# A change to a kernel

A Trainium2 kernel in raw Bass for eight cores. Each change is traced through the code before it is run; then its result is given, and at the end why.

## The inputs

From the reference program:

~~~python
D_MODEL = 1024
BATCH = 8
SEQ = 2048
DEPTH = 1
N_HEADS_A = 8
HEAD_DIM_A = 64
V_DIM_A = 2 * HEAD_DIM_A
QK_WIDTH = N_HEADS_A * 2 * HEAD_DIM_A
ATTN_WIDTH = N_HEADS_A * V_DIM_A
Q_BLOCK = 128
N_GROUPS_B = 8
CHUNK = 128
GMLP_WIDTH = 1024
GROUP_DIM_B = GMLP_WIDTH // N_GROUPS_B
N_BUCKETS = 32
MAX_DISTANCE = 128
D_FF = 2816
N_SUBLAYERS = 3
N_BRANCHES = 2
EPS = 1e-6
COL_Q = 0
COL_K = COL_Q + QK_WIDTH
COL_V = COL_K + QK_WIDTH
COL_U = COL_V + ATTN_WIDTH
COL_GV = COL_U + GMLP_WIDTH
COL_GATE = COL_GV + GMLP_WIDTH
IN_COLS = COL_GATE + N_BRANCHES * D_MODEL
kernel_name = "hybrid_diffattn_gmlp_macaron_adaln"
def setup_inputs(seed: int = 0) -> dict:
    key = jax.random.key(seed)
    ks = jax.random.split(key, 32)
    f32 = jnp.float32
    L, D = DEPTH, D_MODEL
    def nrm(k, shape, fan_in):
        return jax.random.normal(k, shape, f32) * (fan_in ** -0.5)
    def gain(k, shape):
        return 1.0 + 0.05 * jax.random.normal(k, shape, f32)
    return {
        "x": jax.random.normal(ks[0], (BATCH, SEQ, D), f32),
        "c": jax.random.normal(ks[1], (BATCH, D), f32),
        "w_ada": nrm(ks[2], (L, D, N_SUBLAYERS * 3 * D), D) * 0.5,
        "b_ada": 0.02 * jax.random.normal(ks[3], (L, N_SUBLAYERS * 3 * D), f32),
        "w_ffn1_gate": nrm(ks[4], (L, D, D_FF), D),
        "w_ffn1_up": nrm(ks[5], (L, D, D_FF), D),
        "w_ffn1_down": nrm(ks[6], (L, D_FF, D), D_FF),
        "w_in": nrm(ks[7], (L, D, IN_COLS), D),
        "q_norm_g": gain(ks[8], (L, HEAD_DIM_A)),
        "k_norm_g": gain(ks[9], (L, HEAD_DIM_A)),
        "lam_q1": 0.1 * jax.random.normal(ks[10], (L, HEAD_DIM_A), f32),
        "lam_k1": 0.1 * jax.random.normal(ks[11], (L, HEAD_DIM_A), f32),
        "lam_q2": 0.1 * jax.random.normal(ks[12], (L, HEAD_DIM_A), f32),
        "lam_k2": 0.1 * jax.random.normal(ks[13], (L, HEAD_DIM_A), f32),
        "subln_g": gain(ks[14], (L, V_DIM_A)),
        "rel_bias_table": 0.5 * jax.random.normal(ks[15], (N_BUCKETS, N_HEADS_A), f32),
        "gmlp_ln_g": gain(ks[16], (L, GMLP_WIDTH)),
        "gmlp_ln_b": 0.02 * jax.random.normal(ks[17], (L, GMLP_WIDTH), f32),
        "w_spatial": nrm(ks[18], (L, N_GROUPS_B, CHUNK, CHUNK), CHUNK),
        "b_spatial": 1.0 + 0.05 * jax.random.normal(ks[19], (L, N_GROUPS_B, CHUNK), f32),
        "w_a_proj": nrm(ks[20], (L, ATTN_WIDTH, D), ATTN_WIDTH),
        "w_b_proj": nrm(ks[21], (L, GMLP_WIDTH, D), GMLP_WIDTH),
        "w_o": nrm(ks[22], (L, D, D), D),
        "w_ffn2_gate": nrm(ks[23], (L, D, D_FF), D),
        "w_ffn2_up": nrm(ks[24], (L, D, D_FF), D),
        "w_ffn2_down": nrm(ks[25], (L, D_FF, D), D_FF),
    }
~~~

## The kernel

This version passes the check below. Parts that the changes do not touch are left out, as marked.

~~~python
import math
import numpy as np
from contextlib import ExitStack
import concourse.bass as bass
import concourse.mybir as mybir
from concourse.bass_utils import run_bass_kernel_spmd
F32 = mybir.dt.float32
BF16 = mybir.dt.bfloat16
U8 = mybir.dt.uint8
AF = mybir.ActivationFunctionType
ALU = mybir.AluOpType
D = 1024
S = 2048
DFF = 2816
NCH = 8
NT = 4
TB = 512
H = 8
EPS = 1e-6
COL_Q, COL_K, COL_V, COL_U, COL_GV, COL_GATE = 0, 1024, 2048, 3072, 4096, 5120
SLOT = 6144
NSLOT = 3
NFG = 11
LAM_INIT = 0.8 - 0.6 * math.exp(-0.3 * 0)
A_BADA = 0
A_GQ = 72
A_GK = 73
A_GSUB = 74
A_LAM = 75
A_ID = A_LAM + 256
A_GSB = A_ID + 128
NA = A_GSB + 128
B_TRI = 0
B_WST = 128
B_LNG = B_WST + 1024
B_LNB = B_LNG + 8
B_BS = B_LNB + 8
NB = B_BS + 1024
def _pk(W, c0, c1):
    n = c1 - c0
    return np.ascontiguousarray(W[:, c0:c1].reshape(8, 128, n).transpose(1, 0, 2).reshape(128, 8 * n))
Q_PLAN = {3: [("u", 0), ("b", 2), ("a", 0), ("a", 2)],
# ... lines 43 to 46 left out
def slice_list():
    order = [("ada", k) for k in range(18)] + [("ffn1", g) for g in range(NFG)]
    order += [(k, i) for k in ("u", "gv") for i in range(2)] + [("b", i) for i in range(4)]
    order += [("att", h) for h in range(H)] + [("a", i) for i in range(4)] + [("wo", i) for i in range(2)]
    return order + [("ffn2", g) for g in range(NFG)]
def slice_size(kind):
    return {"ada": 4096, "ffn1": 6144, "ffn2": 6144, "att": 3072}.get(kind, 4096)
def build_wblob(inp):
    w_ada = inp["w_ada"][0]
    w_in = inp["w_in"][0]
    parts = []
    for kind, i in slice_list():
        if kind == "ada":
            a = _pk(w_ada, 512 * i, 512 * i + 512)
        elif kind in ("ffn1", "ffn2"):
            if kind == "ffn1":
                Wg, Wu, Wd = inp["w_ffn1_gate"][0], inp["w_ffn1_up"][0], inp["w_ffn1_down"][0]
            else:
                Wg, Wu, Wd = inp["w_ffn2_gate"][0], inp["w_ffn2_up"][0], inp["w_ffn2_down"][0]
            wd = Wd[256 * i:256 * i + 256, :].reshape(2, 128, 1024).transpose(1, 0, 2).reshape(128, 2048)
            a = np.concatenate([_pk(Wg, 256 * i, 256 * i + 256), _pk(Wu, 256 * i, 256 * i + 256), wd], axis=1)
        elif kind == "att":
            a = np.concatenate([_pk(w_in, COL_Q + 128 * i, COL_Q + 128 * i + 128),
                                _pk(w_in, COL_K + 128 * i, COL_K + 128 * i + 128),
# ... lines 71 to 84 left out
        parts.append(a.astype(np.float32, copy=False))
    return np.ascontiguousarray(np.concatenate(parts, axis=1))
def rel_bucket_np(n):
    n = np.asarray(n)
    max_exact = 16
    nf = np.maximum(n, 1).astype(np.float32)
    large = max_exact + (np.log(nf / np.float32(max_exact)) / np.float32(math.log(128 / max_exact))
                         * np.float32(32 - max_exact)).astype(np.int32)
    large = np.minimum(large, 31)
    return np.where(n < max_exact, n, large)
def build_consts(inp):
    cA = np.zeros((128, NA), np.float32)
    cA[:, A_BADA:A_BADA + 72] = inp["b_ada"][0].reshape(72, 128).T
    cA[:, A_GQ] = np.tile(inp["q_norm_g"][0], 2)
    cA[:, A_GK] = np.tile(inp["k_norm_g"][0], 2)
# ... lines 100 to 119 left out
def slice_offsets():
    offs, o = {}, 0
    for key in slice_list():
        offs[key] = o
        o += slice_size(key[0])
    return offs, o
B_UNITS = [(i, T, dd) for i0 in (0, 2) for T in range(4) for i in (i0, i0 + 1) for dd in range(2)]
Q_ORDER = (7, 0, 6, 1, 5, 2, 4, 3)
UNITS = (("q", 3), ("k", 0), ("k", 1), ("k", 2), ("k", 3), ("q", 0), ("q", 2), ("q", 1))
UNIT_RANK = {("q", 3): 1, ("q", 0): 2, ("q", 2): 3, ("q", 1): 4, ("k", 0): 1, ("k", 1): 2, ("k", 2): 3, ("k", 3): 4}
MM_TURNS = (0, 8, 9, 16, 18, 24, 27, 32)
NRM_TURNS = (4, 14, 16, 22, 24, 29, 32, 36)
V_TURNS = (4, 14, 22, 29)
T0 = -20
LAG_T = 6
def attention_steps():
    return [(h, Qb, jp) for h in range(H) for Qb in Q_ORDER
            for jp in [Qb] + [Qb - 1] * (Qb > 0) + list(range(Qb - 1))]
def attention_fill():
    fill = {}
    first = {"nrm": [T0 + 2 * u + 3 for u in range(8)], "mm": [T0 + 2 * u for u in range(8)],
             "v": [T0 + 1 + 4 * u for u in range(4)]}
    later = {"nrm": NRM_TURNS, "mm": MM_TURNS, "v": V_TURNS}
    for kind in ("nrm", "mm", "v"):
        for h in range(H):
            for u, t in enumerate(later[kind] if h else first[kind]):
                fill.setdefault(36 * max(h - 1, 0) + t, []).append((kind, h, u))
    for n, t in enumerate(MM_TURNS):
        fill.setdefault(36 * (H - 1) + t, []).append(("ag", n, 0))
    return fill
def ring_table(order, banks):
    bank, before = {}, {}
    for n, key in enumerate(order):
        bank[key] = banks[n % len(banks)]
        before[key] = order[n - len(banks)] if n >= len(banks) else None
    return bank, before
def ffn1_steps():
    out = []
    for N in range(4):
# ... lines 159 to 165 left out
    out += [("ada", 4), ("ada", 5)]
    halves = [("D", i, p) for i in range(44) for p in range(2)]
    at = 0
    def down():
        nonlocal at
        key = halves[at]
        out.append(key)
        at += 1
        i, p = key[1:]
        if p == 1 and 7 <= i <= 40 and (i - 7) % 3 == 0:
            out.append(("ada", 6 + (i - 7) // 3))
        out.extend({(40, 1): [("sq", 4, 0, 8)], (41, 0): [("sum", 4), ("rs", 4)],
                    (42, 1): [("mod", 5, 0, 4)]}.get((i, p), []))
    down()
    down()
    for i in range(4, 44):
        out.append(("G", i, 0))
        down()
        if i < 8:
            down()
# ... lines 186 to 196 left out
def ffn2_steps():
    out = [("sq", 11, 0, 8), ("G", 0, 0), ("mod", 10, 0, 2), ("G", 0, 1), ("sum", 11), ("rs", 11), ("mod", 10, 2, 4)]
    after = {("G", 1, 0): [("mod", 10, 4, 6)], ("G", 1, 1): [("mod", 10, 6, 8)], ("G", 2, 0): [("mod", 11, 0, 3)],
             ("G", 2, 1): [("mod", 11, 3, 6)], ("D", 1, 1): [("mod", 11, 6, 8)]}
    for i in range(44):
        for p in range(2):
            for key in [("G", i + 1, p)] * (i < 43) + [("D", i, p)]:
                out += [key] + after.get(key, [])
    return out
def ffn_banks(steps):
    ring = []
    for key in steps:
        if key[0] == "D":
            ring += [("down", key[1], 4 * key[2] + d) for d in range(4)]
        elif key[0] in ("sum", "ada"):
            ring.append(key)
    return ring_table(ring, (4, 5, 6, 7))
def gmlp_steps():
    out = []
    after = {0: [("sq", 6, 0, 3)], 1: [("sq", 6, 3, 6)], 2: [("sq", 6, 6, 8), ("mod", 5, 4, 5)],
             3: [("mod", 5, 5, 6), ("sum", 6), ("rs", 6)], 4: [("mod", 5, 6, 7)],
             5: [("mod", 5, 7, 8), ("sq", 7, 0, 2)], 6: [("sq", 7, 2, 4)], 7: [("sq", 7, 4, 6)], 8: [("sq", 7, 6, 8)],
             9: [("sum", 7), ("rs", 7)], 11: [("mod", 7, 0, 1)], 12: [("mod", 7, 1, 2)],
             13: [("mod", 7, 2, 4), ("mask",)], 14: [("mod", 7, 4, 5)], 15: [("mod", 7, 5, 6)]}
# ... lines 221 to 252 left out
def last_steps(NS):
    out = []
    for n in range(8):
        out.append(("turn", NS + n))
        if n % 2 == 0:
            out.append(("ag", 8 + n // 2))
    for n in range(32):
        out.append(("ay", n))
        if 8 <= n < 28:
            out.append(("ag", n + 4))
    return out
def build_program():
# ... lines 265 to 267 left out
    NS = len(steps)
# ... lines 269 to 278 left out
    F_STEPS = (ffn1_steps(), ffn2_steps())
    G_STEPS = gmlp_steps()
    A_STEPS = last_steps(NS)
    fbank, fbefore = zip(*(ffn_banks(s) for s in F_STEPS))
    ubank, ubefore = ring_table([k for k in G_STEPS if k[0] in ("u", "b")], (0, 1))
    pbank, pbefore = ring_table(p_order, (6, 7))
    fixes = []
    nfix = 0
    for h, Qb, jp in steps:
        nfix += 2 if jp == Qb else 1 if jp == Qb - 1 else 0
        fixes.append(nfix)
    xT_d = nc.dram_tensor("xT", [D, S], F32, kind="ExternalInput").ap()
    cv_d = nc.dram_tensor("cv", [128, 8], F32, kind="ExternalInput").ap()
    cA_d = nc.dram_tensor("cA", [128, NA], F32, kind="ExternalInput").ap()
    cB_d = nc.dram_tensor("cB", [128, NB], F32, kind="ExternalInput").ap()
    cC_d = nc.dram_tensor("cC", [32, 264], F32, kind="ExternalInput").ap()
    wb_d = nc.dram_tensor("wblob", [128, WTOT], F32, kind="ExternalInput").ap()
    out_d = nc.dram_tensor("outT", [D, S], F32, kind="ExternalOutput").ap()
    scr_h = nc.dram_tensor("ebscr", [8, 384], BF16, kind="Internal")
    xs_d = nc.dram_tensor("xspill", [NT, 128, 8 * TB], F32, kind="Internal").ap()
    xT_v = xT_d.rearrange("(c p) t -> p c t", p=128)
    out_v = out_d.rearrange("(c p) t -> p c t", p=128)
    with ExitStack() as st:
        def sem(name):
            return st.enter_context(nc.semaphore(name))
        ARENA = 212000
        arena = st.enter_context(nc.sbuf_tensor("arena", [128, ARENA], U8))
        psum = st.enter_context(nc.psum_tensor("psum", [128, 8, 512], F32))
        def view(off, dtype, n):
            nb = n * (4 if dtype == F32 else 2)
            assert off % 4 == 0 and off + nb <= ARENA, (off, nb)
            return arena[:, off:off + nb].bitcast(dtype)
        class Room:
            def __init__(self, at, end):
                self.at, self.end = at, end
            def take(self, dtype, n):
                v = view(self.at, dtype, n)
                self.at += ((n * (4 if dtype == F32 else 2) + 3) // 4) * 4
                assert self.at <= self.end, (self.at, self.end)
                return v
        X_OFF, H_OFF, W_OFF = 0, 65536, 98304
        C_OFF = W_OFF + 36864
        P_OFF = C_OFF + 9216
        U_OFF = P_OFF + 32768
        xb = [view(X_OFF + T * 16384, F32, 8 * TB).rearrange("p (c t) -> p c t", c=8) for T in range(NT)]
        hb = [view(H_OFF + T * 8192, BF16, 8 * TB).rearrange("p (c t) -> p c t", c=8) for T in range(NT)]
        def h_tok(kc, t0, n):
            return hb[t0 // TB][:, kc, t0 % TB:t0 % TB + n]
# ... lines 327 to 329 left out
        ada_w = [view((H_OFF if k < 4 else P_OFF) + 8192 * (k % 4), BF16, 4096) for k in range(18)]
        q_place = {key: (s, n) for s, keys in Q_PLAN.items() for n, key in enumerate(keys)}
        room = Room(C_OFF, P_OFF)
        cA = room.take(F32, NA)
        modT = room.take(F32, 72)
        der = room.take(F32, 48)
        cvs = room.take(F32, 8)
        sc_bf = room.take(BF16, 8)
        ones_b = room.take(BF16, 128)
        bo_b = room.take(BF16, 128)
        idb = room.take(BF16, 128)
        gsb = room.take(F32, 128)
        EB2 = room.take(BF16, 2048).rearrange("p (h q) -> p h q", h=8)
        lamw = room.take(F32, 16)
        gqk = room.take(F32, 1)
        half_neg = room.take(F32, 1)
        room = Room(U_OFF + 24576, ARENA)
        cC = room.take(F32, 264)
        ebrow = room.take(BF16, 384)
        lamtmp = room.take(F32, 128)
        lv = cA[:, A_LAM:A_LAM + 256]
        neg_lam = lamw[:, 4:5]
        gq = cA[:, A_GQ:A_GQ + 1]
        gk = cA[:, A_GK:A_GK + 1]
        g1h = der[:, 40:48]
        class FfnRoom:
            def __init__(self, at):
                r = Room(at, at + 32768)
                self.sq = [r.take(BF16, TB) for _ in range(8)]
                self.tmp = [r.take(F32, TB) for _ in range(2)]
                self.rs = [r.take(F32, TB) for _ in range(4)]
                self.sg = [r.take(F32, TB) for _ in range(2)]
                self.hid = [r.take(BF16, 2 * TB).rearrange("p (j t) -> p j t", j=2) for _ in range(4)]
        fr = [FfnRoom(U_OFF), FfnRoom(P_OFF)]
        norm_room = [fr[0], fr[0], fr[1]]
        norm_sh = [modT[:, 0:8], modT[:, 24:32], modT[:, 48:56]]
        norm_sc = [der[:, 0:8], der[:, 16:24], der[:, 24:32]]
        ffn_hg = [der[:, 8:16], der[:, 32:40]]
        bufA = view(P_OFF, BF16, 8 * S).rearrange("p (c t) -> p c t", c=8)
        gu = bufA
        mbuf = view(U_OFF, BF16, 8 * S).rearrange("p (c t) -> p c t", c=8)
        tbr = [view(U_OFF + 32768, F32, TB), view(W_OFF + 32768, F32, TB), view(W_OFF + 34816, F32, TB)]
        room = Room(X_OFF, X_OFF + 32768)
        cBs = room.take(F32, NB)
# ... lines 374 to 383 left out
        room = Room(X_OFF, H_OFF)
        qTs = [room.take(BF16, S) for _ in range(2)]
        kTs = [room.take(BF16, S) for _ in range(2)]
        VW = 130
# ... lines 388 to 396 left out
        room.at = max(room.at, X_OFF + 49280)
# ... lines 398 to 400 left out
        room = Room(t_end, H_OFF)
# ... lines 402 to 406 left out
        s_adaw = [sem("ada_slot_loaded%d" % i) for i in range(8)]
# ... lines 408 to 410 left out
        s_set = sem("constants_set")
        s_lam = sem("lambda_steps")
        s_lexp = sem("lambda_exps")
        s_silc = sem("silu_of_c")
        s_ebm = sem("bias_row_mm")
        s_ebx = sem("bias_row_exp")
        s_ebw = sem("bias_row_stored")
        s_eb = sem("bias_tile_loaded")
        s_ada = sem("ada_mm")
        s_mod = sem("mod_added")
        s_der = sem("mod_derived")
        s_sq = sem("norm_squares")
        s_sum = sem("norm_sums")
        s_ln = sem("norm_logs")
        s_rs = sem("norm_rs")
        s_nt = sem("first_norm_scaled")
        s_h1 = sem("first_h_written")
        s_nx = sem("norm_scaled")
        s_h = sem("h_written")
# ... lines 430 to 492 left out
        def q_loaded(key):
            slot, n = q_place[key]
            return s_wq[slot], 16 * (n + 1)
        def q_slot(key):
            return qslot[q_place[key][0]]
        def f_slot(f, g):
            return (g + 2 * f) % 3
        def f_loaded(f, g):
            return s_wf[f_slot(f, g)], 16 * ((0, (4, 4, 3)[f_slot(f, g)])[f] + g // 3 + 1)
        def w8(ap, n):
            return ap.rearrange("p (k n) -> p k n", k=n)
        def norm_index(N):
            return N - 4 if N < 6 else N - 5
        def h_ready(T):
            return (s_h6, 8) if T == 2 else (s_h, 8 * norm_index(4 + T) + 8)
        def qk_done(n):
            h, u = divmod(n, 8)
            what, T = UNITS[u]
            return (s_qn if what == "q" else s_kn), 4 * h + UNIT_RANK[UNITS[u]]
        def sp_program(sp):
            sp.dma_start(out=cA[:], in_=cA_d).then_inc(s_const, 16)
            sp.dma_start(out=cvs[:], in_=cv_d).then_inc(s_const, 16)
            sp.dma_start(out=cC[0:32, :], in_=cC_d).then_inc(s_const, 16)
            sp.wait_ge(s_ebx, 1)
            sp.dma_start(out=scr_h.ap(), in_=ebrow[0:8, :]).then_inc(s_ebw, 16)
            sp.wait_ge(s_ebw, 16)
            sp.wait_ge(s_adaw[5], 16)
            for k in range(128):
                sp.dma_start(out=EB2[k:k + 1, :, :],
                             in_=bass.AP(scr_h, 127 - k, [[0, 1], [384, 8], [1, 256]])).then_inc(s_eb, 16)
            for T in range(NT):
                sp.wait_ge(s_res[0], 8 * (40 + T) + 8)
                sp.dma_start(out=xs_d[T], in_=view(X_OFF + T * 16384, F32, 8 * TB)).then_inc(s_xs[T], 16)
            sp.wait_ge(s_nx, 16)
            sp.wait_ge(s_sq, 48)
            sp.wait_ge(s_xs[0], 16)
            sp.wait_ge(s_xs[1], 16)
            sp.dma_start(out=cBs[:], in_=cB_d).then_inc(s_cB, 16)
            sp.wait_ge(s_a, 64)
            sp.wait_ge(s_my, 8)
            for T in range(NT):
                sp.wait_ge(s_xs[T], 16)
                if T == 3:
                    sp.wait_ge(s_m, 32)
                sp.dma_start(out=view(X_OFF + T * 16384, F32, 8 * TB), in_=xs_d[T]).then_inc(s_xr[T], 16)
            for T in range(NT):
                for d in range(NCH):
                    sp.wait_ge(s_res[1], 8 * (40 + T) + d + 1)
                    sp.dma_start(out=out_v[:, d, T * TB:(T + 1) * TB], in_=xb[T][:, d, :]).then_inc(s_out, 16)
            sp.wait_ge(s_out, 16 * 32)
        def pool_x(pool, T):
            pool.dma_start(out=xb[T], in_=xT_v[:, :, T * TB:(T + 1) * TB]).then_inc(s_x[T], 16)
        def pool_ada(pool, k):
            if k >= 8:
                pool.wait_ge(s_ada, k - 3)
            pool.dma_start(out=ada_w[k][:], in_=wb_d[:, offs[("ada", k)]:offs[("ada", k)] + 4096]).then_inc(s_adaw[k % 8], 16)
        def pool_ffn(pool, f, g):
            o = offs[(("ffn1", "ffn2")[f], g)]
            sl, sm = fslot[f_slot(f, g)], s_wf[f_slot(f, g)]
            if (f, g) == (0, 0):
                pool.dma_start(out=sl[:, 0:4096], in_=wb_d[:, o:o + 4096]).then_inc(sm, 16)
                return
            if g >= 3:
                pool.wait_ge(s_down[f], 32 * (g - 2))
            pool.dma_start(out=sl[:], in_=wb_d[:, o:o + 6144]).then_inc(sm, 16)
        def pool_q(pool, key):
            n = slice_size(key[0])
            pool.dma_start(out=q_slot(key)[:, 0:n], in_=wb_d[:, offs[key]:offs[key] + n]).then_inc(q_loaded(key)[0], 16)
        def pool_norm(pool, N):
            k, T = divmod(N, 4)
            ro = norm_room[k]
            pool.wait_ge(s_rs, N + 1)
            for c in range(NCH):
                n = 8 * norm_index(N) + c
                if n >= 2:
                    pool.wait_ge(s_h, n - 1)
                pool.tensor_tensor(ro.tmp[n % 2][:], xb[T][:, c, :], ro.rs[N % 4][:], ALU.mult).then_inc(s_nx, 1)
        def pool_ln(pool, tt):
            sta = stb[tt % 3]
            pool.wait_ge(s_ba, tt + 1)
            if tt == 0:
                pool.wait_ge(s_set, 6)
            if tt >= 3:
                pool.wait_ge(s_vn, tt - 2)
            pool.tensor_scalar(sta[:, 14:15], sta[:, 13:14], EPS, None, ALU.add).then_inc(s_le, 1)
            pool.wait_ge(s_le, tt + 1)
            pool.tensor_tensor(sta[:, 15:16], sta[:, 14:15], half_neg[:, 0:1], ALU.pow).then_inc(s_lr, 1)
            pool.wait_ge(s_lr, tt + 1)
            pool.tensor_scalar(sta[:, 16:17], sta[:, 12:13], sta[:, 15:16], -1.0, ALU.mult, ALU.mult).then_inc(s_lb, 1)
        def pool_turn(pool, t):
            if t >= 0 and t % 36 == 0 and 2 <= t // 36 + 2 < H:
# ... lines 584 to 598 left out
        def pool_program(pool):
# ... lines 600 to 604 left out
            o = offs[("ffn1", 0)]
            pool.dma_start(out=fslot[0][:, 4096:6144], in_=wb_d[:, o + 4096:o + 6144]).then_inc(s_wd0, 16)
            pool_ada(pool, 4)
            pool_ada(pool, 5)
            pool_ffn(pool, 0, 1)
            pool_ada(pool, 6)
            pool_ffn(pool, 0, 2)
            pool_ada(pool, 7)
            for g in range(3, NFG):
                pool_ffn(pool, 0, g)
                pool_ada(pool, g + 5)
            pool_ada(pool, 16)
            pool_ada(pool, 17)
            pool.wait_ge(s_down[0], 32 * 9)
            pool_q(pool, ("u", 0))
            pool.wait_ge(s_down[0], 32 * 10)
            pool_q(pool, ("u", 1))
            pool_norm(pool, 4)
            pool_norm(pool, 5)
            pool.wait_ge(s_down[0], 32 * 11)
            pool_q(pool, ("gv", 0))
            pool_q(pool, ("gv", 1))
# ... lines 627 to 675 left out
        def pe_norm(pe, N, bank):
            ro = norm_room[N // 4]
            for c in range(NCH):
                pe.wait_ge(s_sq, 8 * N + c + 1)
                mm = pe.matmul(psum[:, bank, :], ones_b[:], ro.sq[c][:], start=(c == 0), stop=(c == NCH - 1))
            mm.then_inc(s_sum, 1)
        def pe_ring_free(pe, f, key):
# ... lines 683 to 690 left out
            elif old[0] == "ada":
                pe.wait_ge(s_mod, old[1] + 1)
            else:
                pe.wait_ge(s_ln, old[1] + 1)
        def pe_ada(pe, k):
            key = ("ada", k)
            w = w8(ada_w[k][:], 8)
            bank = fbank[0][key]
            pe.wait_ge(s_adaw[k % 8], 16 * (k // 8 + 1))
            if k == 0:
                pe.wait_ge(s_silc, 1)
            pe_ring_free(pe, 0, key)
            for sub in range(4):
                for kc in range(NCH):
                    mm = pe.matmul(psum[:, bank, sub:sub + 1], w[:, kc, sub * 128:(sub + 1) * 128],
                                   sc_bf[:, kc:kc + 1], start=(kc == 0), stop=(kc == NCH - 1))
            mm.then_inc(s_ada, 1)
        def pe_gate_up(pe, f, i, j):
            g, T = divmod(i, 4)
# ... lines 710 to 745 left out
        def pe_ffn(pe, f):
            for key in F_STEPS[f]:
                if key[0] == "sum":
                    pe_ring_free(pe, f, key)
                    pe_norm(pe, key[1], fbank[f][key])
                elif key[0] == "ada":
                    pe_ada(pe, key[1])
                elif key[0] == "G":
                    pe_gate_up(pe, f, key[1], key[2])
                elif key[0] == "D":
                    pe_down(pe, f, key[1], key[2])
        def pe_ubank_free(pe, key):
            old = ubefore[key]
            if old is None:
                pe.wait_ge(s_silu[0], 88)
            elif old[0] == "u":
                pe.wait_ge(s_u, old[1] + 1)
            else:
                pe.wait_ge(s_mb, old[1] + 1)
# ... lines 765 to 866 left out
        def pe_a_gate(pe, n, bank):
            i, T, dd = n // 8, (n % 8) // 2, n % 2
            if n % 8 == 0:
                pe.wait_ge(*q_loaded(("a", i)))
            wg = w8(q_slot(("a", i))[:, 2048:4096], 8)
            for kc in range(NCH):
                mm = pe.matmul(psum[:, bank, :], wg[:, kc, dd * 128:(dd + 1) * 128], hb[T][:, kc, :],
                               start=(kc == 0), stop=(kc == NCH - 1))
            mm.then_inc(s_ga, 1)
# ... lines 876 to 926 left out
        def pe_values(pe, s):
# ... lines 928 to 937 left out
            for sub in range(2):
                if diag and s > 0:
                    pe.wait_ge(s_od, 2 * block_of[s - 1] + sub + 1)
                for jj in range(2):
                    if diag and jj > sub:
# ... lines 943 to 1012 left out
        def pe_program(pe):
            pe.wait_ge(s_const, 48)
            pe.matmul(psum[0:8, 7, 0:256], cC[0:32, 0:8], cC[0:32, 8:264], start=True, stop=True).then_inc(s_ebm, 1)
            pe.wait_ge(s_set, 3)
            pe_ffn(pe, 0)
            pe_gmlp(pe)
            for t in range(NS):
                pe_turn(pe, t)
            pe_last(pe)
            pe_out(pe)
            pe_ffn(pe, 1)
        def act_squares(act, N, cs):
# ... lines 1025 to 1028 left out
                    act.wait_ge(s_x[T], 16)
                elif k == 1:
                    act.wait_ge(s_res[0], 8 * (40 + T) + 8)
                else:
                    act.wait_ge(s_xo, 8 * T + 8)
                    if T == 0:
                        act.wait_ge(s_ya, 32)
                if N > 0:
                    act.wait_ge(s_sum, N)
            for c in cs:
                act.activation(ro.sq[c][:], xb[T][:, c, :], AF.Square).then_inc(s_sq, 1)
        def act_rs(act, N, bank):
            ro = norm_room[N // 4]
            rs = ro.rs[N % 4]
            act.wait_ge(s_sum, N + 1)
            if 4 <= N < 8:
                act.wait_ge(s_nt, 8 * (N - 3))
            act.activation(rs[:], psum[:, bank, :], AF.Ln, bias=EPS, scale=1.0 / D).then_inc(s_ln, 1)
            act.wait_ge(s_ln, N + 1)
            act.activation(rs[:], rs[:], AF.Exp, scale=-0.5).then_inc(s_rs, 1)
        def act_norm(act, N, c0, c1):
            k, T = divmod(N, 4)
            ro, sc, sh = norm_room[k], norm_sc[k], norm_sh[k]
            if c0 == 0:
                act.wait_ge(s_der, (1, 3, 5)[k])
                act.wait_ge(s_mod, (4, 12, 18)[k])
                if k == 1:
                    act.wait_ge(s_up[0], 2 * (40 + T) + 2)
# ... lines 1057 to 1063 left out
        def act_h(act, T, half):
            ro, sh = norm_room[0], norm_sh[0]
            act.wait_ge(s_der, 1)
            act.wait_ge(s_ada, 4)
            for c in range(4 * half, 4 * half + 4):
                n = 8 * T + c
                act.wait_ge(s_nt, n + 1)
                act.activation(hb[T][:, c, :], ro.tmp[n % 2][:], AF.Identity, bias=sh[:, c:c + 1]).then_inc(s_h1, 1)
        def act_ffn(act, f):
            for key in F_STEPS[f]:
                if key[0] == "sq":
                    act_squares(act, key[1], range(*(key[2:] or (0, 8))))
                elif key[0] == "mod":
                    act_norm(act, *key[1:])
                elif key[0] == "rs":
                    act_rs(act, key[1], fbank[f][("sum", key[1])])
                elif key[0] == "nt":
                    act_h(act, key[1], key[2])
                elif key[0] == "G":
                    n = 2 * key[1] + key[2]
                    act.wait_ge(s_gate[f], n + 1)
                    if n >= 2:
                        act.wait_ge(s_hid[f], n - 1)
                    act.activation(fr[f].sg[key[2]][:], psum[:, key[2], :], AF.Silu).then_inc(s_silu[f], 1)
        def act_gmlp(act):
            act.wait_ge(s_ada, 18)
            for key in G_STEPS:
                if key[0] == "u":
                    n = key[1]
                    T, c = divmod(n, 8)
                    act.wait_ge(s_um, n + 1)
                    act.activation(gu[:, c, T * TB:(T + 1) * TB], psum[:, ubank[("u", n)], :], AF.Gelu).then_inc(s_u, 1)
                elif key[0] == "mod":
                    act_norm(act, *key[1:])
                elif key[0] == "sq":
                    act_squares(act, key[1], range(*key[2:]))
                elif key[0] == "rs":
                    act_rs(act, key[1], key[1])
                elif key[0] == "gv":
                    tt, half = key[1:]
                    n = 2 * tt + half
                    act.wait_ge(s_gvm, n + 1)
                    if tt == 0:
                        act.wait_ge(s_cB, 16)
                    if half == 0 and tt >= 2:
                        act.wait_ge(s_vn, tt - 1)
                        act.wait_ge(s_ba, tt - 1)
                    act.activation(gfb[tt % 2][:, half * 512:(half + 1) * 512], psum[:, 4 + half, :],
                                   AF.Gelu).then_inc(s_gv, 1)
                elif key[0] == "nv":
                    tt = key[1]
                    sta = stb[tt % 3]
                    act.wait_ge(s_lb, tt + 1)
                    act.wait_ge(s_gv, 2 * tt + 2)
                    if tt >= 3:
                        act.wait_ge(s_f, 2 * (tt - 2))
                    act.activation(vnb[tt % 3][:], gfb[tt % 2][:], AF.Identity, bias=sta[:, 16:17],
                                   scale=sta[:, 15:16]).then_inc(s_vn, 1)
                elif key[0] == "b":
                    n = key[1]
                    act.wait_ge(s_gb, n + 1)
                    if n >= 3:
                        act.wait_ge(s_mb, n - 2)
                    act.activation(tbr[n % 3][:], psum[:, 2 + n % 2, :], AF.Tanh, scale=0.5).then_inc(s_tb, 1)
                elif key[0] == "turn":
                    if key[1] == T0:
                        act.wait_ge(s_gu, 32)
                        act.wait_ge(s_f, 32)
                    act_turn(act, key[1])
# ... lines 1133 to 1170 left out
        def act_last(act):
            for n in range(8):
                act_turn(act, NS + n)
            for n in range(8):
                act.wait_ge(s_agc, n + 1)
                act.activation(tgr[n][:], tgr[n][:], AF.Tanh, scale=0.5).then_inc(s_tg, 1)
            for key in A_STEPS:
                if key[0] == "ag":
                    n = key[1]
                    act.wait_ge(s_ga, n + 1)
                    if n >= 12:
                        act.wait_ge(s_my, n - 3)
                    elif n == 8:
                        act.wait_ge(s_qn, 32)
                        act.wait_ge(s_kn, 32)
                        act.wait_ge(s_pst, 64)
                    act.activation(tga[n % 4][:], psum[:, n % 4, :], AF.Tanh, scale=0.5).then_inc(s_tg, 1)
        def act_out(act):
            for T in range(NT):
                if T > 0:
                    act_rs(act, 7 + T, 0)
                if T < 3:
                    act_squares(act, 8 + T, range(8))
                if 0 < T < 3:
                    act_norm(act, 7 + T, 0, 8)
        def act_program(act):
            act.wait_ge(s_const, 48)
            act.activation(sc_bf[:], cvs[:], AF.Silu).then_inc(s_silc, 1)
            act.wait_ge(s_lam, 4)
            act.activation(lamw[:, 2:4], lamw[:, 0:2], AF.Exp).then_inc(s_lexp, 1)
            act.wait_ge(s_ebm, 1)
            act.wait_ge(s_set, 3)
            act.activation(ebrow[0:8, 127:383], psum[0:8, 7, 0:256], AF.Exp).then_inc(s_ebx, 1)
            act_ffn(act, 0)
            act_gmlp(act)
            for t in range(NS):
                act_turn(act, t)
            act_last(act)
            act_out(act)
            act_ffn(act, 1)
        def dve_mod(dve, k):
            dve.wait_ge(s_ada, k + 1)
            dve.tensor_tensor(modT[:, 4 * k:4 * k + 4], psum[:, fbank[0][("ada", k)], 0:4],
                              cA[:, A_BADA + 4 * k:A_BADA + 4 * k + 4], ALU.add).then_inc(s_mod, 1)
            if k == 3:
                dve.wait_ge(s_mod, 4)
                dve.tensor_scalar(der[:, 0:8], modT[:, 8:16], 1.0, None, ALU.add).then_inc(s_der, 1)
            elif k == 5:
                dve.wait_ge(s_mod, 6)
                dve.tensor_scalar(der[:, 8:16], modT[:, 16:24], 0.5, None, ALU.mult).then_inc(s_der, 1)
            elif k == 11:
                dve.wait_ge(s_mod, 12)
                dve.tensor_scalar(der[:, 16:24], modT[:, 32:40], 1.0, None, ALU.add).then_inc(s_der, 1)
                dve.tensor_scalar(der[:, 40:48], modT[:, 40:48], 0.5, None, ALU.mult).then_inc(s_der, 1)
            elif k == 17:
                dve.wait_ge(s_mod, 18)
                dve.tensor_scalar(der[:, 24:32], modT[:, 56:64], 1.0, None, ALU.add).then_inc(s_der, 1)
                dve.tensor_scalar(der[:, 32:40], modT[:, 64:72], 0.5, None, ALU.mult).then_inc(s_der, 1)
        def dve_first_norm(dve, T, half):
            ro, sc = norm_room[0], norm_sc[0]
            dve.wait_ge(s_rs, T + 1)
            dve.wait_ge(s_der, 1)
            for c in range(4 * half, 4 * half + 4):
                n = 8 * T + c
                if n >= 2:
                    dve.wait_ge(s_h1, n - 1)
                dve.scalar_tensor_tensor(ro.tmp[n % 2][:], xb[T][:, c, :], sc[:, c:c + 1], ro.rs[T][:],
                                         ALU.mult, ALU.mult).then_inc(s_nt, 1)
        def dve_hid(dve, f, i, j):
            ro = fr[f]
            n = 2 * i + j
            dve.wait_ge(s_silu[f], n + 1)
            dve.wait_ge(s_up[f], n + 1)
            if f == 0 and n == 0:
                dve.wait_ge(s_ebw, 16)
            if i >= 4 and j == 0:
                dve.wait_ge(s_down[f], 8 * (i - 3))
            dve.tensor_tensor(ro.hid[i % 4][:, j, :], ro.sg[j][:], psum[:, 2 + j, :], ALU.mult).then_inc(s_hid[f], 1)
        def dve_residual(dve, f, i, part):
            T = i % 4
            if f == 0 and i < 4 and part == 0:
                dve.wait_ge(s_x[T], 16)
                dve.wait_ge(s_der, 2)
            for d in range(4 * part, 4 * part + 4):
                dve.wait_ge(s_down[f], 8 * i + d + 1)
                if i >= 4 and d == 0:
                    dve.wait_ge(s_res[f], 8 * (i - 3))
                dve.scalar_tensor_tensor(xb[T][:, d, :], psum[:, fbank[f][("down", i, d)], :], ffn_hg[f][:, d:d + 1],
                                         xb[T][:, d, :], ALU.mult, ALU.add).then_inc(s_res[f], 1)
        def dve_ffn(dve, f):
            for key in F_STEPS[f]:
                if key[0] == "ada":
                    dve_mod(dve, key[1])
                elif key[0] == "nt":
                    dve_first_norm(dve, key[1], key[2])
                elif key[0] == "G":
                    dve_hid(dve, f, key[1], key[2])
                elif key[0] == "D":
                    dve_residual(dve, f, key[1], key[2])
        def dve_spatial(dve, tt):
            for fi in range(2):
                n = 2 * tt + fi
                dve.wait_ge(s_f, n + 1)
                if n >= 2:
                    dve.wait_ge(s_gu, n - 1)
                for gg in range(4):
                    g = 4 * fi + gg
                    dve.scalar_tensor_tensor(tmpb[fi][:, gg * 128:(gg + 1) * 128],
                                             psum[:, 6 + fi, gg * 128:(gg + 1) * 128], lng_c[:, g:g + 1],
                                             bs_bc[:, g * 128:(g + 1) * 128], ALU.mult, ALU.add).then_inc(s_fs, 1)
                dve.wait_ge(s_fs, 4 * (n + 1))
                dve.wait_ge(s_u, 8 * (tt // 4) + 8)
                part = gu[:, 4 * fi:4 * fi + 4, tt * 128:(tt + 1) * 128]
                dve.tensor_tensor(part, part, tmpb[fi][:].rearrange("p (g t) -> p g t", g=4),
                                  ALU.mult).then_inc(s_gu, 1)
        def dve_norm6(dve):
            ro, sc, sh = norm_room[1], norm_sc[1], norm_sh[1]
# ... lines 1288 to 1290 left out
            for c in range(NCH + 1):
                if c < NCH:
# ... lines 1293 to 1296 left out
                    dve.scalar_tensor_tensor(ro.sg[c % 2][:], xb[2][:, c, :], sc[:, c:c + 1], ro.rs[2][:],
                                             ALU.mult, ALU.mult).then_inc(s_n6, 1)
                if c >= 1:
                    dve.wait_ge(s_n6, c)
                    dve.tensor_scalar(hb[2][:, c - 1, :], ro.sg[(c - 1) % 2][:], sh[:, c - 1:c], None,
                                      ALU.add).then_inc(s_h6, 1)
        def dve_gmlp(dve):
            for key in G_STEPS:
                if key == ("rs", 6):
                    dve_norm6(dve)
                elif key[0] == "mask":
                    dve.wait_ge(s_cB, 16)
                    for g in range(8):
                        dve.tensor_tensor(wTm[:, g, :], wst[:, g, :], tri, ALU.mult).then_inc(s_wm, 1)
                elif key[0] == "bsm":
                    for half in range(2):
                        dve.wait_ge(s_bsm, half + 1)
                        for gg in range(4):
                            g = 4 * half + gg
                            part = bs_bc[:, g * 128:(g + 1) * 128]
                            dve.scalar_tensor_tensor(part, psum[:, 6 + half, gg * 128:(gg + 1) * 128],
                                                     lnb_c[:, g:g + 1], part, ALU.mult, ALU.add).then_inc(s_bg, 1)
                    dve.wait_ge(s_bg, 8)
                elif key[0] == "gv":
# ... lines 1321 to 1332 left out
                elif key[0] == "b":
# ... lines 1334 to 1340 left out
                    dve.scalar_tensor_tensor(mbuf[:, 2 * i + dd, T * TB:(T + 1) * TB], tbr[n % 3][:], 1.0,
                                             psum[:, ubank[("b", n)], :], ALU.add, ALU.mult).then_inc(s_mb, 1)
                elif key[0] == "turn":
                    if key[1] == T0:
# ... lines 1345 to 1353 left out
        def dve_bias(dve, s):
            h, Qb, jp = steps[s]
            if Qb - jp > 1:
                return
            dve.wait_ge(s_E, s + 1)
            for c0, w0, wd in ((0, 0, 256), (256, 0, 128)) if jp == Qb else ((256, 128, 128),):
                a = EB2[:, h, w0:w0 + wd]
                bias = bass.AP(a.tensor, a.offset, [list(a.ap[0]), [0, 2], list(a.ap[1])])
                part = Eb[s % 4][:, :, c0:c0 + wd]
                dve.tensor_tensor(part, part, bias, ALU.mult).then_inc(s_fix, 1)
        def dve_block(dve, q):
            rc = rcb[q % 4]
# ... lines 1366 to 1380 left out
        def dve_turn(dve, t):
# ... lines 1382 to 1406 left out
            for kind, h, u in fill.get(t - 2, []):
                if kind == "nrm" and UNITS[u][0] == "k":
                    n = 8 * h + u
                    T = UNITS[u][1]
# ... lines 1411 to 1415 left out
                elif kind == "nrm":
                    n = 8 * h + u
                    T = UNITS[u][1]
# ... lines 1419 to 1453 left out
        def dve_last(dve):
            for key in A_STEPS:
                if key[0] == "turn":
                    dve_turn(dve, key[1])
                elif key[0] == "ay":
# ... lines 1459 to 1466 left out
                    dve.scalar_tensor_tensor(tya[n % 2][:], gate[:], 1.0, psum[:, 4 + n % 2, :],
                                             ALU.add, ALU.mult).then_inc(s_my, 1)
                    dve.wait_ge(s_my, n + 1)
                    dve.tensor_tensor(part, tya[n % 2][:], part, ALU.add).then_inc(s_m, 1)
        def dve_out(dve):
            for n in range(32):
                T, d = divmod(n, 8)
                dve.wait_ge(s_o, n + 1)
                if d == 0:
                    dve.wait_ge(s_xr[T], 16)
                dve.scalar_tensor_tensor(xb[T][:, d, :], psum[:, 4 + n % 4, :], g1h[:, d:d + 1], xb[T][:, d, :],
                                         ALU.mult, ALU.add).then_inc(s_xo, 1)
        def dve_program(dve):
            dve.memset(ones_b[:], 1.0).then_inc(s_set, 1)
# ... lines 1481 to 1489 left out
            dve.tensor_scalar(gsb[:], cA[:, A_GSB:A_GSB + 128], 1.0 - LAM_INIT, None, ALU.mult)
            dve.tensor_tensor(lamtmp[:, 0:64], lv[:, 0:64], lv[:, 64:128], ALU.mult).then_inc(s_lam, 1)
            dve.tensor_tensor(lamtmp[:, 64:128], lv[:, 128:192], lv[:, 192:256], ALU.mult).then_inc(s_lam, 1)
            dve.wait_ge(s_lam, 2)
            dve.reduce_sum(lamw[:, 0:1], lamtmp[:, 0:64], mybir.AxisListType.X).then_inc(s_lam, 1)
# ... lines 1495 to 1513 left out
_CACHE = {}
def kernel(**inp):
    x = np.asarray(inp["x"], np.float32)
    c = np.asarray(inp["c"], np.float32)
    inp = {k: np.asarray(v) for k, v in inp.items()}
    wblob = build_wblob(inp)
    cA, cB, cC = build_consts(inp)
    if "nc" not in _CACHE:
        _CACHE["nc"] = build_program()
    nc = _CACHE["nc"]
    in_maps = []
    for b in range(8):
        in_maps.append({"xT": np.ascontiguousarray(x[b].T), "cv": np.ascontiguousarray(c[b].reshape(8, 128).T),
                        "cA": cA, "cB": cB, "cC": cC, "wblob": wblob})
    res = run_bass_kernel_spmd(nc, in_maps, core_ids=list(range(8)))
    out = np.stack([np.asarray(res.results[b]["outT"]).T for b in range(8)])
    return np.ascontiguousarray(out.astype(np.float32))
~~~

## The check

Each version is built for the chip and then run in the instruction-level simulator with its race detector on. The run must end, and the outputs must be finite and agree with the reference within bounds. A version can fail by a data race, a semaphore race, a deadlock, NaN or inf, wrong values, a read of memory that it has not written, or a refusal by the build. The simulator fills memory that was never written with NaN and refuses most reads of bytes that still belong to an earlier tile.

## Change 1, to the kernel above

~~~diff
--- before.py
+++ after.py
@@ -58,6 +58,8 @@
     for kind, i in slice_list():
         if kind == "ada":
             a = _pk(w_ada, 512 * i, 512 * i + 512)
+            if i >= 6:
+                a = w_ada[:, 512 * i:512 * i + 512].reshape(1024, 4, 128).transpose(2, 1, 0).reshape(128, 4096)
         elif kind in ("ffn1", "ffn2"):
             if kind == "ffn1":
                 Wg, Wu, Wd = inp["w_ffn1_gate"][0], inp["w_ffn1_up"][0], inp["w_ffn1_down"][0]
@@ -172,8 +174,9 @@
         out.append(key)
         at += 1
         i, p = key[1:]
-        if p == 1 and 7 <= i <= 40 and (i - 7) % 3 == 0:
-            out.append(("ada", 6 + (i - 7) // 3))
+        n = 2 * (i - 6) + p
+        if 0 <= n < 66 and (n + 1) * 48 // 66 > n * 48 // 66:
+            out.append(("adv", 6 + n * 48 // 66 // 4, n * 48 // 66 % 4))
         out.extend({(40, 1): [("sq", 4, 0, 8)], (41, 0): [("sum", 4), ("rs", 4)],
                     (42, 1): [("mod", 5, 0, 4)]}.get((i, p), []))
     down()
@@ -289,6 +292,7 @@
         fixes.append(nfix)
     xT_d = nc.dram_tensor("xT", [D, S], F32, kind="ExternalInput").ap()
     cv_d = nc.dram_tensor("cv", [128, 8], F32, kind="ExternalInput").ap()
+    cr_d = nc.dram_tensor("cr", [128, D], F32, kind="ExternalInput").ap()
     cA_d = nc.dram_tensor("cA", [128, NA], F32, kind="ExternalInput").ap()
     cB_d = nc.dram_tensor("cB", [128, NB], F32, kind="ExternalInput").ap()
     cC_d = nc.dram_tensor("cC", [32, 264], F32, kind="ExternalInput").ap()
@@ -343,6 +347,7 @@
         lamw = room.take(F32, 16)
         gqk = room.take(F32, 1)
         half_neg = room.take(F32, 1)
+        adacc = room.take(F32, 4)
         room = Room(U_OFF + 24576, ARENA)
         cC = room.take(F32, 264)
         ebrow = room.take(BF16, 384)
@@ -361,6 +366,9 @@
                 self.sg = [r.take(F32, TB) for _ in range(2)]
                 self.hid = [r.take(BF16, 2 * TB).rearrange("p (j t) -> p j t", j=2) for _ in range(4)]
         fr = [FfnRoom(U_OFF), FfnRoom(P_OFF)]
+        crow_f = view(U_OFF + 8192, F32, D)
+        crow = view(U_OFF + 6144, BF16, D)
+        adj = view(U_OFF, F32, D)
         norm_room = [fr[0], fr[0], fr[1]]
         norm_sh = [modT[:, 0:8], modT[:, 24:32], modT[:, 48:56]]
         norm_sc = [der[:, 0:8], der[:, 16:24], der[:, 24:32]]
@@ -417,6 +425,9 @@
         s_ebw = sem("bias_row_stored")
         s_eb = sem("bias_tile_loaded")
         s_ada = sem("ada_mm")
+        s_cr = sem("c_row_loaded")
+        s_crow = sem("silu_of_c_row")
+        s_adv = sem("ada_row_sums")
         s_mod = sem("mod_added")
         s_der = sem("mod_derived")
         s_sq = sem("norm_squares")
@@ -516,6 +527,8 @@
             sp.wait_ge(s_ebx, 1)
             sp.dma_start(out=scr_h.ap(), in_=ebrow[0:8, :]).then_inc(s_ebw, 16)
             sp.wait_ge(s_ebw, 16)
+            sp.wait_ge(s_h1, 32)
+            sp.dma_start(out=crow_f[:], in_=cr_d).then_inc(s_cr, 16)
             sp.wait_ge(s_adaw[5], 16)
             for k in range(128):
                 sp.dma_start(out=EB2[k:k + 1, :, :],
@@ -543,7 +556,9 @@
         def pool_x(pool, T):
             pool.dma_start(out=xb[T], in_=xT_v[:, :, T * TB:(T + 1) * TB]).then_inc(s_x[T], 16)
         def pool_ada(pool, k):
-            if k >= 8:
+            if k >= 10:
+                pool.wait_ge(s_mod, k - 3)
+            elif k >= 8:
                 pool.wait_ge(s_ada, k - 3)
             pool.dma_start(out=ada_w[k][:], in_=wb_d[:, offs[("ada", k)]:offs[("ada", k)] + 4096]).then_inc(s_adaw[k % 8], 16)
         def pool_ffn(pool, f, g):
@@ -611,10 +626,11 @@
             pool_ffn(pool, 0, 2)
             pool_ada(pool, 7)
             for g in range(3, NFG):
+                pool_ada(pool, g + 5)
+                if g == NFG - 1:
+                    pool_ada(pool, 16)
+                    pool_ada(pool, 17)
                 pool_ffn(pool, 0, g)
-                pool_ada(pool, g + 5)
-            pool_ada(pool, 16)
-            pool_ada(pool, 17)
             pool.wait_ge(s_down[0], 32 * 9)
             pool_q(pool, ("u", 0))
             pool.wait_ge(s_down[0], 32 * 10)
@@ -1035,6 +1051,8 @@
                         act.wait_ge(s_ya, 32)
                 if N > 0:
                     act.wait_ge(s_sum, N)
+                if N == 4:
+                    act.wait_ge(s_mod, 18)
             for c in cs:
                 act.activation(ro.sq[c][:], xb[T][:, c, :], AF.Square).then_inc(s_sq, 1)
         def act_rs(act, N, bank):
@@ -1079,6 +1097,9 @@
                     act_rs(act, key[1], fbank[f][("sum", key[1])])
                 elif key[0] == "nt":
                     act_h(act, key[1], key[2])
+                elif key == ("adv", 6, 0):
+                    act.wait_ge(s_cr, 16)
+                    act.activation(crow[:], crow_f[:], AF.Silu).then_inc(s_crow, 1)
                 elif key[0] == "G":
                     n = 2 * key[1] + key[2]
                     act.wait_ge(s_gate[f], n + 1)
@@ -1086,7 +1107,7 @@
                         act.wait_ge(s_hid[f], n - 1)
                     act.activation(fr[f].sg[key[2]][:], psum[:, key[2], :], AF.Silu).then_inc(s_silu[f], 1)
         def act_gmlp(act):
-            act.wait_ge(s_ada, 18)
+            act.wait_ge(s_mod, 18)
             for key in G_STEPS:
                 if key[0] == "u":
                     n = key[1]
@@ -1208,9 +1229,25 @@
             act_last(act)
             act_out(act)
             act_ffn(act, 1)
+        def dve_ada(dve, k, sub):
+            n = 4 * (k - 6) + sub
+            if n == 0:
+                dve.wait_ge(s_crow, 1)
+            else:
+                dve.wait_ge(s_adv, n)
+            if sub == 0:
+                dve.wait_ge(s_adaw[k % 8], 16 * (k // 8 + 1))
+                dve.wait_ge(s_mod, k)
+            dve.scalar_tensor_tensor(adj[:], ada_w[k][:, sub * D:(sub + 1) * D], 1.0, crow[:], ALU.mult, ALU.mult,
+                                     accum_out=adacc[:, sub:sub + 1]).then_inc(s_adv, 1)
+            if sub == 3:
+                dve.wait_ge(s_adv, n + 1)
+                dve_mod(dve, k)
         def dve_mod(dve, k):
-            dve.wait_ge(s_ada, k + 1)
-            dve.tensor_tensor(modT[:, 4 * k:4 * k + 4], psum[:, fbank[0][("ada", k)], 0:4],
+            if k < 6:
+                dve.wait_ge(s_ada, k + 1)
+            sums = psum[:, fbank[0][("ada", k)], 0:4] if k < 6 else adacc[:]
+            dve.tensor_tensor(modT[:, 4 * k:4 * k + 4], sums,
                               cA[:, A_BADA + 4 * k:A_BADA + 4 * k + 4], ALU.add).then_inc(s_mod, 1)
             if k == 3:
                 dve.wait_ge(s_mod, 4)
@@ -1261,6 +1298,8 @@
             for key in F_STEPS[f]:
                 if key[0] == "ada":
                     dve_mod(dve, key[1])
+                elif key[0] == "adv":
+                    dve_ada(dve, key[1], key[2])
                 elif key[0] == "nt":
                     dve_first_norm(dve, key[1], key[2])
                 elif key[0] == "G":
@@ -1524,6 +1563,7 @@
     in_maps = []
     for b in range(8):
         in_maps.append({"xT": np.ascontiguousarray(x[b].T), "cv": np.ascontiguousarray(c[b].reshape(8, 128).T),
+                        "cr": np.ascontiguousarray(np.broadcast_to(c[b], (128, D))),
                         "cA": cA, "cB": cB, "cC": cC, "wblob": wblob})
     res = run_bass_kernel_spmd(nc, in_maps, core_ids=list(range(8)))
     out = np.stack([np.asarray(res.results[b]["outT"]).T for b in range(8)])
~~~

### Trace

1. The hunks in order.
 - `build_wblob`: ada slices with i >= 6 get a new packing, still 128 x 4096.
 - `ffn1_steps`: ("ada", 6..17) become ("adv", k, sub) keys.
 - `cr_d`: a new 128 x 1024 fp32 input.
 - `adacc`: 16 bytes in the constants room.
 - `crow_f`, `crow`, `adj`: views over fr[0].
 - Three semaphores: s_cr, s_crow, s_adv.
 - `sp_program`: waits s_h1 >= 32, then loads crow_f.
 - `pool_ada`: s_mod replaces s_ada for k >= 10. Pool loop: ada loads go ahead of ffn loads.
 - `act_squares` N == 4 waits s_mod 18. `act_ffn` makes crow. `act_gmlp` waits s_mod 18 instead of s_ada 18.
 - `dve_ada` is new, `dve_mod` is split, `dve_ffn` gets the adv branch, and the host supplies cr.

2. Packing. `w_ada[:, 512*i:512*i+512].reshape(1024, 4, 128).transpose(2, 1, 0)` gives [p, sub, row] with value W[row, 512i + 128sub + p]. `ada_w[k][:, sub*D:(sub+1)*D]` is then all 1024 rows of output column 128sub + p on partition p. `cr` holds c[b] in natural row order on every partition, so the row sum is silu(c) . W for that column. The old matmul put output p of block sub in psum[p, sub]; adacc[:, sub] on partition p is the same element. The bias slice and modT slice are unchanged. Values agree, with bf16 operands as before (wblob is fp32 and the Pool DMA casts; crow is bf16).

3. Step numbering. n = 2(i-6)+p, and a key appears when (n+1)*48//66 exceeds n*48//66. n=0: 0 against 0, none. n=1 (i=6, p=1): index 0, giving ("adv",6,0). n=2: index 1. n=3: 192//66=2, none. n=4: index 2. n=5 (i=8, p=1): index 3, so ada 6 closes there. Middle: index 24 (ada 12 sub 0) needs n+1 >= 34.4, so n=34, i=23. Last: n=65, index 47, ada 17 sub 3, at i=38, p=1. The total is 48, every index once, since the increment never exceeds 1.

4. PSUM ring. `ffn_banks` appends only D, sum and "ada" keys; "adv" is not "ada", so twelve entries vanish. Could the bank of ("sum", 4) shift against the GMLP code? The sum follows D(41,0), after the last removed ada at D(40,1), and 12 is a multiple of 4, so its bank and all later ones are the same. Between, banks move consistently for PE, ACT and DVE, because all read `fbank`. `fbank[0][("ada", k)]` is evaluated only in the k < 6 arm of the conditional, so no missing key.

5. Addresses inside fr[0], relative to U_OFF. sq occupies 0-8192, tmp 8192-12288, rs from 12288, sg from 20480, hid from 24576. adj is 0-4096 (sq[0..3]), crow 6144-8192 (sq[6..7]), crow_f 8192-12288 (exactly tmp). They do not overlap each other, rs, sg, hid, cC or lamtmp.

6. Does the crow_f load meet a live tmp? SP waits `s_h1, 32`: all 4 x 8 `act_h` reads of tmp have completed, and the DVE writes came before those. The next tmp writer is `pool_norm(pool, 4)`, which waits s_rs 5. That comes after ("sq",4), whose new wait is s_mod 18, and s_mod 18 follows s_crow, the completion of the read of crow_f. Ordered on both sides.

7. crow and adj against sq. The first norms' sq bytes are read by PE. `act_h` for T=3 needs s_nt, which needs s_rs 4, hence s_sum 4, incremented by the last matmul of N=3; matmuls complete in order. SP's s_h1 wait and then ACT's `s_cr` wait carry that to the crow write, and DVE's `s_crow` wait carries it to adj. The next sq writer is N=4, behind `act.wait_ge(s_mod, 18)`. The eighteenth increment follows DVE's wait `s_adv, n + 1` with n=47, so every adj write and crow read is complete. The outer condition in `act_squares` is left out, but N=4 is issued as one call over channels 0-8.

8. DVE same-engine hazards. The Trainium skill's VectorE page says the pipe drain does not make a read after write safe, so waits are needed. For n >= 1, `dve.wait_ge(s_adv, n)` orders the write after write on adj. `dve.wait_ge(s_mod, k)` at sub 0 orders the adacc rewrite after the previous mod read. The mod reads adacc after s_adv n+1. For k=6, s_mod 6 comes from ada 5, placed earlier in the list. Does s_adv fire only when the accumulator has landed? The semaphore is attached to the operation itself; how the builder splits it is not printed.

9. Operand legality. in0 and in1 are bf16 [128,1024] in SBUF, out is fp32 [128,1024], accum_out is fp32 [128,1], all starting at partition 0, so the different-quadrant hang has no A instruction. The skill recognises operations that also write their accumulator. It does not state what reduction `scalar_tensor_tensor` applies there; a sum is what this code needs, and that remains a small open point.

10. ada_w slots. k >= 4 sits at P_OFF + 8192*(k%4), so k overwrites k-4. k=8 waits s_ada 5 and k=9 waits s_ada 6; PE still performs six, so both are reachable. k=10 waits s_mod 7, meaning ada 6 is finished. k=17 waits s_mod 14, meaning ada 13. s_mod k-3 is exactly the completion of k-4. DVE's load waits: k=6 on s_adaw[6] >= 16, k=14 on the same semaphore >= 32, k=16 on s_adaw[0] >= 48. Each reuse is issued after the earlier user ended, so increments cannot mix.

11. Deadlock through Pool order. Could `pool_ada(g+5)` ahead of `pool_ffn(g)` starve PE? g=5: needs ada 6 at D(8,1), while group 5 is first used at G 20. g=10: ada 15, 16, 17 need s_mod 12, 13, 14; ada 13 ends near D 28, while group 10 is first used at G 40. D trails G by only a few, since the loop issues downs between the gates, with extra ones for i < 8 (part of the loop is left out). The other direction: ada 13 is loaded after `pool_ffn(0,7)`, which waits s_down 160 (i <= 19), and is first used at D(25,1). ada 14 follows a wait for i <= 23 and is used at D(28,1). ada 15 follows i <= 27 and is used at D(31,0). ada 9 follows i <= 3 and is used at D(14,1). Every load is released before DVE blocks on it.

12. SP. The s_h1 wait comes after the s_ebw store, so DVE's first hid wait on s_ebw is not held. EB2 loads are delayed, but they feed only attention. ACT's crow wait is at D(6,1); the prologue placing the "nt" keys is left out, yet G 3 needs hb[3] complete, so s_h1 reaches 32 before D(6,1). No loop.

13. Removed s_ada counts. `act_gmlp` writes gu over P_OFF; the last readers there are now DVE, and s_mod 18 covers them. Printed s_ada waits are 4, 5, 6 and k+1 for k < 6. Unprinted ones in pe_gmlp or pool_program cannot be judged. ("u", 0) used to be loaded before ada 17 finished at i=40, so its slot already lay outside live ada bytes.

14. Constants room: 2348 + 288 + 192 + 32 + 16 + 768 + 512 + 4096 + 64 + 4 + 4 = 8324, plus 16 is 8340, under 9216. `cr` is named identically in the input map and `dram_tensor`. The shapes of `crow_f[:]` and `cr_d` match.

15. Weighing. No fault was met. The riskiest new access is the adj/crow scratch over sq, closed at the end by `act.wait_ge(s_mod, 18)` and at the start by `sp.wait_ge(s_h1, 32)`. The remaining doubt is the accumulator form of the VectorE instruction and unprinted s_ada waits. The forecast is that the version will pass.

Verdict before the run: it passes the check (chance of passing: 84 in 100).

### Result

The version passed the check. It also gave the right result on a Trainium2 chip.

## Why change 1 passed

A near version deadlocked:

~~~text
DeadlockException: Deadlock detected!
simulate(): machine quiescent with 5 timeline(s) still parked — deadlock:
  Core 0: SP waits for ACT, ACT waits for DVE, DVE waits for SP.
  Core 0: SP is stuck at I-24162 (EventSemaphore, just before kernel.py:528): first_h_written (Sem142) is 12 and must be >= 32. ACT I-15441 (Activation, kernel.py:1089) would add 1, but comes 1 instruction after I-15440, where ACT is stuck; 19 more instructions would add to it.
[cut]
~~~

From that version to this one:

~~~diff
--- before.py
+++ after.py
@@ -525,9 +525,9 @@
             sp.dma_start(out=cvs[:], in_=cv_d).then_inc(s_const, 16)
             sp.dma_start(out=cC[0:32, :], in_=cC_d).then_inc(s_const, 16)
-            sp.wait_ge(s_h1, 32)
-            sp.dma_start(out=crow_f[:], in_=cr_d).then_inc(s_cr, 16)
             sp.wait_ge(s_ebx, 1)
             sp.dma_start(out=scr_h.ap(), in_=ebrow[0:8, :]).then_inc(s_ebw, 16)
             sp.wait_ge(s_ebw, 16)
+            sp.wait_ge(s_h1, 32)
+            sp.dma_start(out=crow_f[:], in_=cr_d).then_inc(s_cr, 16)
             sp.wait_ge(s_adaw[5], 16)
             for k in range(128):
~~~

The easiest place to break was where `sp_program` takes the new `sp.wait_ge(s_h1, 32)`, since SP runs its instructions in order. It stands after `scr_h` has been stored and `sp.wait_ge(s_ebw, 16)`. That store needs only `s_ebx`, which ACT raises before `act_ffn`, so it is free of `s_h1`.

`dve_hid` holds the first gate product on `if f == 0 and n == 0: dve.wait_ge(s_ebw, 16)`. The near version placed the s_h1 wait and the `crow_f` load before the store, so `s_ebw` could not rise. The message has SP waiting for ACT, ACT for DVE and DVE for SP, with `first_h_written` at 12 of 32. Twelve is T=0 plus the first half of T=1, and the missing 20 are I-15441 and the 19 after it. ACT likely sat on `act.wait_ge(s_nt, n + 1)`, and DVE likely on the `s_ebw` wait; the message prints neither wait.

The rule comes from the code: an in-order queue must not wait for a count that depends on its own later increment. The scratch itself holds because `act.wait_ge(s_mod, 18)` precedes the next squares, after the last `s_adv`.

The trace in hindsight. The forecast was right. Step 12 decided it: "DVE's first hid wait on s_ebw is not held" names the wait that the near version blocked. Steps 6 and 7 close the scratch reuse. Recounted: 48 keys ending at D(38,1), 8340 of 9216 bytes, `s_down` 160 before ada 13 and its first use at D(25,1).

Step 9's doubt, whether `accum_out` sums, is settled by the right values in the simulator and on the chip. Steps 7, 11, 12 and 13 leaned partly on left-out lines (`act_squares`, `ffn1_steps`, `pe_gmlp`, `pool_program`); the pass shows that nothing there breaks this version.

To carry over. When a wait is added to an in-order DMA queue, list the increments that stand after it on that queue and check that none of them is needed, through the other engines, to reach the awaited count.
